# Transformer encoder layer with gated linear attention and top-four mixture of experts

A Trainium2 kernel in Tile, and a series of changes to it. Each change is traced through the code, then its result is given.

The kernel takes 256 tokens of width 1024 through a bidirectional gated linear attention block, a residual with layer norm, a router that picks four of 32 experts, and a second layer norm. The expert loop gathers up to 64 rows per expert with one-hot matmuls, runs the gate-up product, `swiglu` and the down product, and adds the weighted rows into four PSUM banks named `acc` through `scatter`, or through `spill` for the last expert; `overflow` handles experts with more than 64 tokens. Weight chunks stream over the sync queue into 23 ring slots of one buffer each, so a chunk's load waits for the last read of the tile that held its slot before. Short-lived PSUM tiles alternate between two banks through `misc`. Tile orders the engines by the accesses to each tile, and tiles that share a tag pass its slots on in code order.

## The inputs

The reference program's inputs, by name, type and shape:

~~~text
x: float32 [1, 256, 1024]
ln1_g: float32 [1, 1024]
ln1_b: float32 [1, 1024]
ln2_g: float32 [1, 1024]
ln2_b: float32 [1, 1024]
gla_w_in: float32 [1, 1024, 3104]
gla_gate_w2: float32 [1, 2, 16, 512]
gla_gate_b: float32 [1, 2, 512]
gla_norm_g: float32 [1, 256]
gla_w_out: float32 [1, 1024, 1024]
hy_w_in: float32 [0, 1024, 3072]
hy_b_in: float32 [0, 3072]
hy_conv_w: float32 [0, 3, 3072]
hy_conv_b: float32 [0, 3072]
hy_ffn_w1: float32 [0, 33, 64]
hy_ffn_b1: float32 [0, 64]
hy_sin_freq: float32 [0, 2, 64]
hy_ffn_w2: float32 [0, 64, 64]
hy_ffn_b2: float32 [0, 64]
hy_ffn_w3: float32 [0, 64, 4096]
hy_filt_bias: float32 [0, 2, 1024]
hy_w_out: float32 [0, 1024, 1024]
hy_b_out: float32 [0, 1024]
na_w_in: float32 [0, 1024, 3072]
na_b_in: float32 [0, 3072]
na_rpb: float32 [0, 32, 15, 31]
na_w_out: float32 [0, 1024, 1024]
na_b_out: float32 [0, 1024]
moe_router_w: float32 [1, 1024, 32]
moe_router_b: float32 [1, 32]
moe_w_gu: float32 [1, 32, 1024, 2048]
moe_b_gu: float32 [1, 32, 2048]
moe_w_down: float32 [1, 32, 1024, 1024]
moe_b_down: float32 [1, 32, 1024]
~~~

## The kernel

This version passes the check below.

~~~python
import concourse.bass as bass
import concourse.tile as tile
from concourse import mybir
from concourse._compat import with_exitstack
F32 = mybir.dt.float32
BF = mybir.dt.bfloat16
F32R = mybir.dt.float32r
I32 = mybir.dt.int32
U32 = mybir.dt.uint32
U8 = mybir.dt.uint8
AF = mybir.ActivationFunctionType
OP = mybir.AluOpType
AX = mybir.AxisListType
L, D, P = 256, 1024, 128
H, DK, DV = 4, 128, 256
NE, TOPK, CAP = 32, 4, 64
WIN = 3104
ALPHA = 2.0 ** 0.25
NSLOT = 23
NCH = 12
@with_exitstack
def encoder_kernel(ctx, tc, x, ln1_g, ln1_b, ln2_g, ln2_b, w_in, gate_w2, gate_b, norm_g, w_out,
                   router_w, router_b, w_gu, b_gu, w_down, b_down, out):
    nc = tc.nc
    dve, act, pe, pool, sync = nc.vector, nc.scalar, nc.tensor, nc.gpsimd, nc.sync
    ring = ctx.enter_context(tc.tile_pool(name="ring", bufs=1))
    fixed = ctx.enter_context(tc.tile_pool(name="fixed", bufs=1))
    work = ctx.enter_context(tc.tile_pool(name="work", bufs=2))
    psum = ctx.enter_context(tc.tile_pool(name="psum", bufs=1, space=bass.MemoryType.PSUM))
    dpool = ctx.enter_context(tc.tile_pool(name="dpool", bufs=1, space=bass.MemoryType.DRAM))
    ctx.enter_context(tc.manual_schedule())
    def slot(i, name, shape=(P, 2048), dt=F32):
        return ring.tile(list(shape), dt, name=name, tag=f"s{i}")
    def keep(shape, name, dt=F32, tag=None):
        return fixed.tile(list(shape), dt, name=name, **({"tag": tag} if tag else {}))
    def bank(i, name, shape=(P, 512), dt=F32):
        return psum.tile(list(shape), dt, name=name, tag=f"b{i}")
    def dram(t, off, ap):
        return bass.AP(tensor=t.tensor, offset=t.offset + off, ap=ap)
    def mm(o, l, r, start, stop):
        pe.matmul(o, l, r, start=start, stop=stop, skip_group_check=True)
    def mm3(o, lh, ll, rh, rl, start, stop):
        mm(o, lh, rh, start, False)
        mm(o, lh, rl, False, False)
        mm(o, ll, rh, False, stop)
    def cleave(src, hi, lo, eng):
        act.activation(hi, src, AF.Copy)
        eng.tensor_sub(lo, src, hi.bitcast(F32))
    def cleave_w(src, sh, sl, name, eng):
        hi, lo = (slot(i, name + p, (P, 2, 1024), F32R) for i, p in ((sh, "h"), (sl, "l")))
        cleave(src, hi, lo, eng)
        return hi, lo
    def copy(i, o, a):
        if i:
            act.activation(o, a, AF.Copy)
        else:
            dve.tensor_copy(o, a)
    order = [3, 18, 20, 6, 11, 7, 9, 4, 19, 13, 14, 21, 22, 2, 15, 5, 17, 12, 8, 16, 10, 1, 0]
    chunks = {}
    nload = [0]
    def weight(s, name, e, c, last=False):
        if last and c >= 8:
            t = slot(s, name, (P, 4, 512))
            h, j = divmod(c - 8, 2)
            n = 1 + (c == 11)
            for i in range(n):
                m = 4 // n
                sync.dma_start(t[:, i * m:(i + 1) * m, :],
                               dram(w_down, e * D * D + (j * 4 + i * m) * P * D + h * 512,
                                    [[D, P], [P * D, m], [1, 512]]))
            return t
        if c < 8:
            t = slot(s, name, (P, 2 * D))
            src = dram(w_gu, 0, [[2 * D, P], [1, 2 * D]])
            o = c * P * 2 * D
            big = D * 2 * D
        else:
            t = slot(s, name, (P, 2, D))
            src = dram(w_down, 0, [[D, P], [P * D, 2], [1, D]])
            o = (c - 8) * 2 * P * D
            big = D * D
        src = bass.AP(tensor=src.tensor, offset=src.offset + o + e * big, ap=[list(a) for a in src.ap])
        sync.dma_start(t, src)
        return t
    def next_slot():
        order.append(order.pop(0))
        return order[-1]
    late = {}
    def load_next():
        i = nload[0]
        if i == NCH * (NE - 5) and "ln2" not in late:
            if "rows" in late:
                late["ln2"] = slot(order.pop(0), "ln2", (P, 2, D))
                return
            late["rows"] = rows = slot(order.pop(0), "rows", (2, D))
            act.dma_start(rows[0:1], dram(ln2_g, 0, [[D, 1], [1, D]]))
            act.dma_start(rows[1:2], dram(ln2_b, 0, [[D, 1], [1, D]]))
        elif i < NCH * NE:
            chunks[i] = weight(next_slot(), f"w{i}", i // NCH, i % NCH, i // NCH == NE - 1)
            nload[0] += 1
    xs = slot(0, "xs", (P, 2, D))
    for t in range(2):
        for c in range(2):
            sync.dma_start(xs[:, t, c * 512:(c + 1) * 512], dram(x, t * P * D + c * 512, [[D, P], [1, 512]]))
    mis = slot(1, "mis")
    wgl = mis[:, 0:256].rearrange("p (k c) -> p k c", k=8)
    rw = mis[:, 256:512].rearrange("p (k c) -> p k c", k=8)
    ngb = mis[:, 768:1024]
    glow = mis[:33, 1024:1280]
    rbb = mis[:, 1536:1568]
    sum10 = mis[:, 1632:1696]
    lnT = keep((P, 16), "lnT")
    lnr = mis[:16, 1712:1840]
    sync.dma_start(wgl, dram(w_in, 3072, [[WIN, P], [P * WIN, 8], [1, 32]]))
    wgf = keep((P, 256), "wgf")
    wg = wgf.rearrange("p (k c) -> p k c", k=8)
    gT = wgf[:NE, :]
    c10 = keep((P, 2 * NE), "c10")
    sg = keep((P, 3, D), "sg", tag="xp")
    w2p = sg[:33, 2, :].rearrange("p (d c) -> p d c", d=2)
    pool.memset(w2p, 0.0)
    pool.memset(glow[32:33], 1.0)
    for d in range(2):
        act.dma_start(w2p[d * 16:(d + 1) * 16, d, :], dram(gate_w2, d * 16 * 512, [[512, 16], [1, 512]]))
    act.dma_start(w2p[32:33], dram(gate_b, 0, [[1024, 1], [512, 2], [1, 512]]))
    def load_in(ss, col, name):
        ts = []
        for c in range(4):
            t = slot(ss[c], f"{name}{c}", (P, 2, 1024))
            sync.dma_start(t, dram(w_in, 2 * c * P * WIN + col, [[WIN, P], [P * WIN, 2], [1, 1024]]))
            ts.append(t)
        return ts
    wqk = load_in((2, 3, 4, 5), 0, "wqk")
    sync.dma_start(ngb, dram(norm_g, 0, [[0, P], [1, DV]]))
    sync.dma_start(rw, dram(router_w, 0, [[NE, P], [P * NE, 8], [1, NE]]))
    sync.dma_start(rbb, dram(router_b, 0, [[0, P], [1, NE]]))
    sync.dma_start(lnr[0:8], dram(ln1_g, 0, [[P, 8], [1, P]]))
    sync.dma_start(lnr[8:16], dram(ln1_b, 0, [[P, 8], [1, P]]))
    wv = load_in((6, 7, 8, 9), 1024, "wv")
    ints = slot(19, "ints", (P, 10, P), I32)
    ji, jp, xor = (ints[:, i, :] for i in range(3))
    pool.iota(ji, pattern=[[1, P]], base=0, channel_multiplier=0)
    pool.iota(jp, pattern=[[0, P]], base=0, channel_multiplier=1)
    ident = keep((P, P), "ident")
    dve.tensor_tensor(ident, ji, jp, op=OP.is_equal)
    dve.tensor_tensor(xor, ji, jp, op=OP.bitwise_xor)
    alphai = work.tile([P, P], F32, name="alphai", tag="w")
    dve.tensor_scalar(alphai, ident, ALPHA, None, op0=OP.mult)
    tri = keep((P, P), "tri", BF)
    dve.tensor_tensor(tri, jp, ji, op=OP.is_lt)
    masks = keep((P, 7, P), "masks", U8, tag="wT")
    for i in range(7):
        mk = ints[:, 3 + i, :]
        dve.tensor_scalar(mk, xor, 1 << i, None, op0=OP.bitwise_and)
        pool.tensor_copy(masks[:, i, :], mk)
    ones = keep((P, P), "ones", BF)
    pool.memset(ones, 1.0)
    onesf = keep((P, P), "onesf")
    pool.memset(onesf, 1.0)
    iota32 = keep((P, NE), "iota32", U32)
    pool.iota(iota32, pattern=[[1, NE]], base=0, channel_multiplier=0)
    slots2 = keep((P, 2, CAP), "slots2")
    pool.iota(slots2, pattern=[[0, 2], [1, CAP]], base=1, channel_multiplier=0,
              allow_small_or_imprecise_dtypes=True)
    sel = keep((96, NE), "sel", BF)
    for r in range(3):
        dve.tensor_copy(sel[r * 32:(r + 1) * 32, :], ident[r * 32:(r + 1) * 32, r * 32:(r + 1) * 32])
    eps = keep((P, 2), "eps")
    pool.memset(eps[:, 0:1], 1e-6)
    pool.memset(eps[:, 1:2], 1e-5)
    dummy = keep((P, 1), "dummy")
    def preload(f):
        act.activation(dummy, eps[:, 0:1], f)
    wgs = slot(21, "wgs", (P, 2, 8, 32), F32R)
    wgs = (wgs[:, 0], wgs[:, 1])
    xT = (slot(10, "xTh", (P, 8, L), F32R), slot(22, "xTl", (P, 8, L), F32R))
    n = 0
    for t in range(2):
        for kk in range(2):
            pb = bank(n % 4, "pxT")
            for k in range(4):
                pe.transpose(pb[:, k * P:(k + 1) * P], xs[:, t, (kk * 4 + k) * P:(kk * 4 + k + 1) * P], ident)
            hi, lo = (v[:, kk * 4:kk * 4 + 4, t * P:(t + 1) * P] for v in xT)
            cleave(pb.rearrange("p (k t) -> p k t", k=4), hi, lo, dve)
            n += 1
            if n == 1:
                cleave(wgl, wgs[0], wgs[1], pool)
    pg = bank(4, "pglow")
    for k in range(8):
        mm3(pg[:32, :L], wgs[0][:, k, :], wgs[1][:, k, :], xT[0][:, k, :], xT[1][:, k, :], k == 0, k == 7)
    dve.tensor_copy(glow[:32], pg[:32, :L])
    wqk[0] = cleave_w(wqk[0], 16, 19, "wqk0", pool)
    A = slot(11, "A", (P, 2, H, L))
    na = slot(12, "na", (P, 4, 512))
    av = A.rearrange("p d (a h) t -> p (d a) (h t)", a=2)
    def gate_logits():
        for i in range(4):
            d, hh = divmod(i, 2)
            pb = bank(i, "plog")
            for h in range(2):
                hd = hh * 2 + h
                mm(pb[:, h * L:(h + 1) * L], w2p[:, d, hd * DK:(hd + 1) * DK], glow, True, True)
            dve.tensor_scalar(av[:, i, :], pb, 0.0, None, op0=OP.min)
            dve.scalar_tensor_tensor(na[:, i, :], av[:, i, :], 2.0, pb, op0=OP.mult, op1=OP.subtract)
        wqk[1] = cleave_w(wqk[1], 17, 2, "wqk1", dve)
        for i in range(4):
            act.activation(na[:, i, :], na[:, i, :], AF.Exp)
            if i == 1:
                wqk[2] = cleave_w(wqk[2], 18, 3, "wqk2", pool)
        wqk[3] = cleave_w(wqk[3], 20, 4, "wqk3", dve)
        for i in range(4):
            act.activation(na[:, i, :], na[:, i, :], AF.Ln, bias=1.0)
            dve.tensor_sub(av[:, i, :], av[:, i, :], na[:, i, :])
        for i in range(4):
            act.activation(av[:, i, :], av[:, i, :], AF.Exp, scale=1.0 / 16.0)
    QT = slot(13, "QT", (P, 2, H, L))
    KT = slot(14, "KT", (P, 2, H, L))
    KQ = slot(15, "KQ", (P, 2, H, L))
    scale = DK ** -0.5
    gate_logits()
    pqk = [bank(4 + h, "pqk") for h in range(H)]
    for c in range(4):
        hi, lo = wqk[c]
        for h in range(H):
            for j in range(2):
                cs = slice(j * 512 + h * DK, j * 512 + (h + 1) * DK)
                for kk in range(2):
                    k = 2 * c + kk
                    mm3(pqk[h][:, j * L:(j + 1) * L], hi[:, kk, cs], lo[:, kk, cs], xT[0][:, k, :], xT[1][:, k, :],
                        j == 0 and k == 0, k == 7)
        if c == 1:
            pt = bank(0, "plnT")
            pe.transpose(pt[:, :16], lnr, ident[:16, :16])
            dve.tensor_copy(lnT, pt[:, :16])
            dve.tensor_mul(wg, rw, lnT[:, 0:8][:, :, None].to_broadcast([P, 8, NE]))
            dve.tensor_reduce(sum10[:, :NE], wg.rearrange("p k e -> p e k"), axis=AX.X, op=OP.add)
            dve.tensor_mul(rw, rw, lnT[:, 8:16][:, :, None].to_broadcast([P, 8, NE]))
            dve.tensor_reduce(sum10[:, NE:], rw.rearrange("p k e -> p e k"), axis=AX.X, op=OP.add)
        if c == 2:
            pt = bank(1, "pc10")
            mm(pt[:, :64], onesf, sum10, True, True)
            dve.tensor_copy(c10, pt[:, :64])
            dve.tensor_add(c10[:, NE:], c10[:, NE:], rbb)
    steps = []
    def step(eng):
        i = len(steps)
        t = slot((16, 5, 17)[i % 3], f"step{i}", (P, 2, 1024), F32R)
        cleave((wv + wog)[i // 2][:, i % 2, :], t[:, 0], t[:, 1], eng)
        steps.append(t)
    wog = []
    step(dve)
    step(dve)
    for h in range(H):
        pb = pqk[h]
        act.activation(KQ[:, 1, h, :], pb[:, :L], AF.Copy, scale=scale)
        act.activation(KQ[:, 0, h, :], pb[:, L:], AF.Copy)
        dve.tensor_copy(KT[:, 0, h, :], pb[:, L:])
        pool.tensor_copy(KT[:, 1, h, :], KQ[:, 0, h, :])
        for j, d in ((0, 1), (1, 0)):
            dve.tensor_mul(QT[:, j, h, :], KQ[:, 1, h, :], A[:, d, h, :])
    step(dve)
    wog = load_in((19, 21, 2, 12), 2048, "wog")
    bg = slot(4, "bg", (96, 2 * D))
    bp = keep((96, 2 * D), "bp", BF)
    for r in range(3):
        sync.dma_start(bg[r * 32:(r + 1) * 32, :], dram(b_gu, 0, [[2 * D, NE], [1, 2 * D]]))
    for _ in range(4):
        load_next()
    bias_rows = [slice(64, 96), slice(32, 64), slice(64, 96)]
    def bias_sub(i):
        q = bias_rows[i]
        pool.tensor_sub(bg[q], bg[q], bp[q])
    def bias_copy(i):
        q = bias_rows[i]
        act.activation(bp[q], bg[q], AF.Copy)
    vob = (0, 1, 6, 7)
    pvo = {}
    def proj(i):
        k = i % 8
        hi, lo = steps[i][:, 0], steps[i][:, 1]
        for b in range(4):
            t, nn = divmod(b, 2)
            cs = slice(nn * 512, (nn + 1) * 512)
            ts = slice(t * P, (t + 1) * P)
            if k == 0:
                pvo[b] = bank(vob[b], "pvo")
            pb = pvo[b]
            mm3(pb, xT[0][:, k, ts], xT[1][:, k, ts], hi[:, cs], lo[:, cs], k == 0, k == 7)
            if i == 7:
                act.activation(vv[0][:, t, cs], pb, AF.Copy)
            elif i == 15:
                sgs = sg[:, t, cs]
                act.activation(sgs, pb, AF.Sigmoid)
                dve.tensor_mul(sgs, sgs, pb)
                pool.tensor_mul(sgs.rearrange("p (h v) -> p h v", h=2),
                                sgs.rearrange("p (h v) -> p h v", h=2),
                                ngb[:, None, :].to_broadcast([P, 2, DV]))
    AT = [keep((P, H, 2, P), f"AT{i}", tag=f"sw{i}") for i in range(2)]
    TT = [A, sg[:, 2, :].rearrange("p (d h m) -> p d h m", d=2, h=H)]
    tts = keep((P, D), "tts", tag="ya")
    off = 0
    for lev in range(2, 8):
        w = 2 * H * (L >> lev)
        TT.append(tts[:, off:off + w].rearrange("p (d h m) -> p d h m", d=2, h=H))
        off += w
    def qview(h, half, b):
        base = QT[:, 0, h, half * P:(half + 1) * P]
        ap = [list(base.ap[0]), [2 * b, P // (2 * b)], [H * L + b, 2]]
        if b > 1:
            ap.append([1, b])
        return bass.AP(tensor=base.tensor, offset=base.offset, ap=ap)
    scb = {}
    def score_level(lev):
        for hh in range(2):
            pb = bank(2 + (2 * (lev + 1) + hh) % 4, "psc")
            scb[lev, hh] = pb
            for h in range(2):
                hd = hh * 2 + h
                for half in range(2):
                    o = pb[:, (h * 2 + half) * P:(h * 2 + half + 1) * P]
                    kk = KQ[:, 0, hd, half * P:(half + 1) * P]
                    mm(o, kk, KQ[:, 1, hd, half * P:(half + 1) * P] if lev < 0 else qview(hd, half, 1 << lev),
                       True, True)
    def score_store(lev):
        for hh in range(2):
            dst = AT[0][:, hh * 2:hh * 2 + 2].rearrange("p h a t -> p (h a) t")
            src = scb[lev, hh].rearrange("p (a t) -> p a t", a=4)
            if lev < 0:
                dve.tensor_copy(dst, src)
            else:
                dve.copy_predicated(dst, masks[:, lev:lev + 1, :].to_broadcast([P, 4, P]), src)
    def advance(lev):
        b = 1 << lev
        tv = TT[lev].rearrange("p d h (m s) -> p d (h m) s", s=2)
        g = H * L // (2 * b)
        def decay(T, j, s, d):
            v = T[:, j].rearrange("p h (m s r) -> p (h m) s r", s=2, r=b)[:, :, s, :]
            dve.tensor_mul(v, v, tv[:, d, :, 1 - s:2 - s].to_broadcast([P, g, b]))
        for j in range(2):
            decay(KT, j, j, j)
        if lev < 6:
            for j in range(2):
                kv, kc = (T.rearrange("p h (m s r) -> p (h m) s r", s=2, r=2 * b)[:, :, j, :]
                          for T in (KT[:, j], KQ[:, 0]))
                act.activation(kc, kv, AF.Copy)
        decay(QT, 1, 1, 0)
        decay(QT, 0, 0, 1)
        t2 = TT[lev + 1].rearrange("p d h m -> p d (h m)")
        dve.tensor_mul(t2, tv[:, :, :, 0], tv[:, :, :, 1])
        score_store(lev)
    wo = []
    def load_wo(s):
        c = len(wo)
        t = slot(s, f"wo{c}", (P, 4, 512))
        sync.dma_start(t, dram(w_out, (c % 2) * 4 * P * D + (c // 2) * 512, [[D, P], [P * D, 4], [1, 512]]))
        wo.append(t)
    wos = []
    def step_wo(s, eng):
        i = len(wos)
        t = slot(s, f"wos{i}", (P, 2, 2, 512), F32R)
        cleave(wo[i // 2][:, i % 2 * 2:i % 2 * 2 + 2, :], t[:, 0], t[:, 1], eng)
        wos.append(t)
    vv = []
    score_level(-1)
    score_store(-1)
    for lev in range(7):
        score_level(lev)
        advance(lev)
        if lev == 0:
            load_next()
        proj(2 * lev)
        step(dve)
        if lev == 1:
            bias_copy(0)
            bias_sub(2)
        proj(2 * lev + 1)
        if lev < 6:
            step(dve)
        if lev == 0:
            act.activation(bp, bg, AF.Copy)
            bias_sub(0)
            bias_sub(1)
        elif lev < 3:
            bias_copy(lev)
        if lev == 1:
            vv.append(slot(8, "vv", (P, 2, D)))
        elif lev == 4:
            load_wo(21)
        elif lev == 5:
            load_wo(2)
        elif lev < 6:
            load_next()
            if lev == 2:
                load_next()
    step_wo(5, pool)
    load_wo(15)
    for jt in range(2):
        pb = bank(2 + jt, "poff")
        for h in range(H):
            js, is_ = slice(jt * P, (jt + 1) * P), slice((1 - jt) * P, (2 - jt) * P)
            mm(pb[:, h * P:(h + 1) * P], KT[:, jt, h, js], QT[:, 1 - jt, h, is_], True, True)
        copy(jt, AT[1][:, :, jt, :], pb.rearrange("p (h t) -> p h t", h=H))
    load_next()
    load_next()
    preload(AF.Sigmoid)
    proj(14)
    load_wo(12)
    step_wo(17, pool)
    proj(15)
    preload(AF.Sqrt)
    ss = work.tile([P, 2, H], F32, name="ss", bufs=1)
    rstd = work.tile([P, 2, H], F32, name="rstd", bufs=1)
    o2 = sg
    junk = keep((P, DV), "junk", tag="ya")
    o2T = [slot(i, f"o2T{i}", (P, 2, 4, L), F32R) for i in (8, 1)]
    po = {}
    def values(t, hh):
        pb = bank(4 - t * 2 + hh, "po")
        hs = slice(hh * 2, hh * 2 + 2)
        for h in range(2):
            hd = hh * 2 + h
            for jt in range(2):
                lhs = AT[0][:, hd, t, :] if jt == t else AT[1][:, hd, jt, :]
                mm(pb[:, h * DV:(h + 1) * DV], lhs, vv[0][:, jt, hd * DV:(hd + 1) * DV], jt == 0, jt == 1)
        for h in range(2):
            hd = hh * 2 + h
            act.activation(junk, pb[:, h * DV:(h + 1) * DV], AF.Square, accum_out=ss[:, t, hd:hd + 1])
        act.activation(rstd[:, t, hs], ss[:, t, hs], AF.Sqrt, scale=1.0 / DV, bias=eps[:, 0:1])
        dve.reciprocal(rstd[:, t, hs], rstd[:, t, hs])
        for h in range(2):
            hd = hh * 2 + h
            cs = slice(hd * DV, (hd + 1) * DV)
            dve.scalar_tensor_tensor(o2[:, t, cs], pb[:, h * DV:(h + 1) * DV], rstd[:, t, hd:hd + 1], sg[:, t, cs],
                                     op0=OP.mult, op1=OP.mult)
    def turn_o(t, kk):
        pb = bank(6 + kk, "poT")
        for k in range(4):
            kb = kk * 4 + k
            pe.transpose(pb[:, k * P:(k + 1) * P], o2[:, t, kb * P:(kb + 1) * P], ident)
        hi, lo = (o2T[kk][:, i, :, t * P:(t + 1) * P] for i in range(2))
        cleave(pb.rearrange("p (k t) -> p k t", k=4), hi, lo, dve)
    values(0, 0)
    step_wo(16, dve)
    values(0, 1)
    values(1, 0)
    turn_o(0, 0)
    turn_o(0, 1)
    step_wo(10, dve)
    values(1, 1)
    zT = keep((P, 8, P), "zT", tag="sw0")
    ln1 = (keep((P, D), "ln1g", tag="sw1"), keep((P, D), "ln1b", tag="ya"))
    act.dma_start(ln1[0], dram(ln1_g, 0, [[0, P], [1, D]]))
    act.dma_start(ln1[1], dram(ln1_b, 0, [[0, P], [1, D]]))
    ph = {}
    def out_proj(t, nn, k0=0, k1=8):
        if k0 == 0:
            ph[t, nn] = bank(((0, 1), (2, 3))[t][nn], "ph")
        for k in range(k0, k1):
            w = wos[nn * 4 + k // 2][:, :, k % 2, :]
            o = o2T[k // 4][:, :, k % 4, t * P:(t + 1) * P]
            mm3(ph[t, nn], o[:, 0], o[:, 1], w[:, 0], w[:, 1], k == 0, k == 7)
    xp = keep((P, 2, 3, D), "xp", BF, tag="xp")
    lnst = work.tile([P, 2, 2, 6], F32, name="lnst", bufs=1)
    mv = work.tile([P, 2, 2], F32, name="mv", bufs=1)
    rs = work.tile([P, 2], F32, name="rs", bufs=1)
    sd = work.tile([P, 2], F32, name="sd", bufs=1)
    posp = keep((P, 2, NE), "posp")
    gate = keep((P, 2, NE), "gate")
    mask = keep((P, 2, NE), "mask", BF)
    eqs = keep((P, 2, TOPK, NE), "eqs", tag="wT")
    dfs = work.tile([P, 2, TOPK], F32, name="dfs", bufs=1)
    exs = work.tile([P, 2, TOPK], F32, name="exs", bufs=1)
    sm = work.tile([P, 2], F32, name="sm", bufs=1)
    lg = work.tile([P, 2, NE], F32, name="lg", bufs=1)
    pl = []
    def residual(t, nn, n=1):
        w = 512 // n
        for i in range(n):
            cs = slice(nn * 512 + i * w, nn * 512 + (i + 1) * w)
            dve.scalar_tensor_tensor(xs[:, t, cs], xs[:, t, cs], ALPHA, ph[t, nn][:, i * w:(i + 1) * w],
                                     op0=OP.mult, op1=OP.add)
        dve.bn_stats(lnst[:, t, nn, :], xs[:, t, nn * 512:(nn + 1) * 512])
    def turn_z(t, nn, n=1):
        pb = bank(6 + nn, "pzT")
        for i in range(n):
            ks = range(i * 4 // n, (i + 1) * 4 // n)
            for k in ks:
                kb = nn * 4 + k
                pe.transpose(pb[:, k * P:(k + 1) * P], xs[:, t, kb * P:(kb + 1) * P], ident)
            act.activation(zT[:, nn * 4 + ks[0]:nn * 4 + ks[-1] + 1, :],
                           pb[:, ks[0] * P:(ks[-1] + 1) * P].rearrange("p (k t) -> p k t", k=len(ks)), AF.Copy)
    def stats(t):
        dve.bn_aggr(mv[:, t, :], lnst[:, t])
        act.activation(sd[:, t:t + 1], mv[:, t, 1:2], AF.Sqrt, bias=eps[:, 1:2])
        dve.tensor_scalar(lg[:, t, :], c10[:, :NE], mv[:, t, 0:1], None, op0=OP.mult)
    def inverse(t):
        dve.reciprocal(rs[:, t:t + 1], sd[:, t:t + 1])
        dve.scalar_tensor_tensor(lg[:, t, :], c10[:, NE:], sd[:, t:t + 1], lg[:, t, :], op0=OP.mult, op1=OP.subtract)
    def router(t, k0, k1):
        if not pl:
            pl.append(bank(0, "plg"))
        if t and len(pl) == 1:
            pl.append(bank(2, "plg"))
        for k in range(k0, k1):
            mm(pl[t][:, :NE], zT[:, k, :], wg[:, k, :], k == 0, k == 7)
    def normed(t, nn, nb=None):
        cs = slice(nn * 512, (nn + 1) * 512)
        if nb is None:
            dve.tensor_scalar(xs[:, t, cs], xs[:, t, cs], mv[:, t, 0:1], rs[:, t:t + 1], op0=OP.subtract, op1=OP.mult)
        else:
            act.activation(xs[:, t, cs], xs[:, t, cs], AF.Identity, scale=rs[:, t:t + 1], bias=nb)
    def first_part(t, nn):
        cs = slice(nn * 512, (nn + 1) * 512)
        act.activation(xp[:, t, 0, cs], xs[:, t, cs], AF.Copy)
    rests = [keep((P, D), "rest", tag="bdn"), zT.rearrange("p k t -> p (k t)")]
    def part(t, nn, i, eng=pool):
        cs = slice(nn * 512, (nn + 1) * 512)
        rest = rests[t][:, cs]
        if i == 0:
            eng.tensor_sub(rest, xs[:, t, cs], xp[:, t, 0, cs])
        elif i == 1:
            act.activation(xp[:, t, 1, cs], rest, AF.Copy)
        else:
            eng.tensor_sub(xp[:, t, 2, cs], rest, xp[:, t, 1, cs])
    mx = work.tile([P, 2, 8], F32, name="mx", bufs=1)
    mi = work.tile([P, 2, 8], U32, name="mi", bufs=1)
    oh0 = work.tile([P, 2, CAP], BF, name="oh")
    pp = []
    def top(t):
        dve.tensor_add(lg[:, t, :], lg[:, t, :], pl[t][:, :NE])
        dve.max(mx[:, t, :], lg[:, t, :])
        dve.max_index(mi[:, t, :], mx[:, t, :], lg[:, t, :])
        dve.tensor_tensor(eqs[:, t], iota32[:, None, :].to_broadcast([P, TOPK, NE]),
                          mi[:, t, :TOPK, None].to_broadcast([P, TOPK, NE]), op=OP.is_equal)
        with nc.allow_low_precision(reason="0 or 1"):
            dve.tensor_reduce(mask[:, t, :], eqs[:, t].rearrange("p k e -> p e k"), axis=AX.X, op=OP.add)
        if t == 0:
            pp.append(bank(1, "ppos"))
            mm(pp[0][:, :NE], tri, mask[:, 0, :], True, True)
            mm(pp[0][:, NE:2 * NE], ones, mask[:, 0, :], False, False)
        else:
            mm(pp[0][:, NE:2 * NE], tri, mask[:, 1, :], False, True)
    def places():
        dve.scalar_tensor_tensor(posp.rearrange("p t e -> p (t e)"), pp[0][:, :2 * NE], 1.0,
                                 mask.rearrange("p t e -> p (t e)"), op0=OP.add, op1=OP.mult)
        dve.tensor_tensor(oh0, slots2, posp[:, :, 0:1].to_broadcast([P, 2, CAP]), op=OP.is_equal)
    px0 = []
    def gather0(i):
        if not px0:
            px0.extend(bank(6 + kk, "pxg") for kk in range(2))
        for kk in range(2):
            for t in range(2):
                for k in range(4):
                    mm(px0[kk][:, k * CAP:(k + 1) * CAP], xp[:, t, i, (kk * 4 + k) * P:(kk * 4 + k + 1) * P],
                       oh0[:, t, :], t == 0 and i == 0 and k == 0, t == 1 and i == 2)
    def gates():
        dve.tensor_sub(dfs, mx[:, :, :TOPK], mx[:, :, 0:1].to_broadcast([P, 2, TOPK]))
        for t in range(2):
            act.activation(exs[:, t], dfs[:, t], AF.Exp, scale=rs[:, t:t + 1], accum_out=sm[:, t:t + 1])
        dve.reciprocal(sm, sm)
        dve.tensor_mul(exs, exs, sm[:, :, None].to_broadcast([P, 2, TOPK]))
        for t in range(2):
            dve.tensor_mul(eqs[:, t], eqs[:, t], exs[:, t, :, None].to_broadcast([P, TOPK, NE]))
        dve.tensor_reduce(gate, eqs.rearrange("p t k e -> p t e k"), axis=AX.X, op=OP.add)
    def bias_mm(pgl, e):
        for c in range(4):
            mm(pgl[c // 2][(c % 2) * 64:(c % 2) * 64 + 64, :], sel[:, e:e + 1].to_broadcast([96, CAP]),
               bp[:, c * 512:(c + 1) * 512], True, False)
    acc = {}
    def start_acc(t, nn):
        acc[t * 2 + nn] = bank(t * 2 + nn, "acc")
        mm(acc[t * 2 + nn], alphai, rests[0][:, nn * 512:(nn + 1) * 512], True, False)
    def affine(t, nn):
        cs = slice(nn * 512, (nn + 1) * 512)
        r = rests[0][:, cs]
        dve.tensor_add(r, xp[:, t, 0, cs], xp[:, t, 1, cs])
        dve.tensor_add(r, r, xp[:, t, 2, cs])
        dve.tensor_mul(r, r, ln1[0][:, cs])
        dve.tensor_add(r, r, ln1[1][:, cs])
    out_proj(0, 0, 0, 4)
    turn_o(1, 0)
    turn_o(1, 1)
    out_proj(0, 0, 4, 6)
    out_proj(1, 0, 0, 2)
    step_wo(5, pool)
    out_proj(1, 0, 2, 4)
    step_wo(17, dve)
    out_proj(1, 0, 4, 6)
    step_wo(16, dve)
    out_proj(0, 0, 6, 8)
    residual(0, 0)
    out_proj(1, 0, 6, 8)
    residual(1, 0)
    step_wo(10, pool)
    out_proj(0, 1, 0, 2)
    turn_z(0, 0)
    out_proj(1, 1, 0, 2)
    router(0, 0, 4)
    out_proj(0, 1, 2, 4)
    turn_z(1, 0)
    out_proj(1, 1, 2, 4)
    router(1, 0, 4)
    out_proj(0, 1, 4, 8)
    residual(0, 1)
    stats(0)
    out_proj(1, 1, 4, 6)
    turn_z(0, 1)
    inverse(0)
    normed(0, 0)
    first_part(0, 0)
    part(0, 0, 0)
    normed(0, 1)
    first_part(0, 1)
    part(0, 1, 0)
    out_proj(1, 1, 6, 8)
    residual(1, 1, 2)
    router(0, 4, 8)
    turn_z(1, 1, 2)
    stats(1)
    pgu0 = [bank(4 + i, f"pgu{i}") for i in range(2)]
    bias_mm(pgu0, 0)
    router(1, 4, 8)
    part(0, 0, 1)
    part(0, 0, 2)
    part(0, 1, 1)
    top(0)
    inverse(1)
    nb1 = work.tile([P, 1], F32, name="nb1", bufs=1)
    dve.scalar_tensor_tensor(nb1, mv[:, 1, 0:1], -1.0, rs[:, 1:2], op0=OP.mult, op1=OP.mult)
    normed(1, 0)
    normed(1, 1, nb1)
    first_part(1, 0)
    first_part(1, 1)
    part(1, 0, 0)
    top(1)
    places()
    part(1, 1, 0, dve)
    part(0, 1, 2)
    part(1, 0, 1)
    part(1, 1, 1)
    part(1, 0, 2, dve)
    part(1, 1, 2, dve)
    for i in range(3):
        gather0(i)
    sx = keep((P, 2, 512), "sx", tag="sw0")
    xgf = sx[:, 0, :]
    xg = xgf.rearrange("p (k s) -> p k s", k=8)
    tmp = {}
    def open_tiles():
        tmp["g"] = keep((P, 2, 512), "gl", tag="sw1")
        tmp["ya"] = keep((P, 2, 512), "ya", tag="ya")
        tmp["bdn"] = keep((NE, D), "bdn", tag="bdn")
        act.dma_start(tmp["bdn"], dram(b_down, 0, [[D, NE], [1, D]]))
    wT = keep((P, L), "wT", tag="wT")
    turn = [0]
    def misc(name):
        turn[0] ^= 1
        return bank(6 + turn[0], name)
    def scaled(pbs, xg):
        for h in range(2):
            o, i = xg[:, h * 4:h * 4 + 4, :], pbs[h].rearrange("p (k s) -> p k s", k=4)
            g, b = (lnT[:, j * 8 + h * 4:j * 8 + h * 4 + 4][:, :, None].to_broadcast([P, 4, CAP]) for j in range(2))
            dve.tensor_mul(o, i, g)
            dve.tensor_add(o, o, b)
    def gather(pcol, xg):
        oh = work.tile([P, 2, CAP], BF, name="oh")
        for t in range(2):
            dve.tensor_scalar(oh[:, t, :], slots2[:, 0, :], pcol(t), None, op0=OP.is_equal)
        pb = misc("pxg")
        for k in range(8):
            for i in range(6):
                mm(pb[:, k * CAP:(k + 1) * CAP], xp[:, i // 3, i % 3, k * P:(k + 1) * P], oh[:, i // 3, :],
                   i == 0, i == 5)
        return lambda: scaled((pb[:, :4 * CAP], pb[:, 4 * CAP:]), xg)
    def combine_w(pcol, gcol):
        pb = misc("pW")
        for t in range(2):
            w = work.tile([P, 2, CAP], F32, name="w", tag="w")
            dve.tensor_scalar(w, slots2, pcol(t), gcol(t), op0=OP.is_equal, op1=OP.mult)
            pe.transpose(pb[:, t * P:(t + 1) * P], w.rearrange("p a s -> p (a s)"), ident)
        return lambda: act.activation(wT, pb[:, :L], AF.Copy)
    def first_product(chunk, xg, pgl, bias, after=None, between=None):
        if not pgl:
            pgl = [bank(4 + i, f"pgu{i}") for i in range(2)]
            bias(pgl)
        for k in range(8):
            w = chunk(k)
            for c in range(4):
                mm(pgl[c // 2][(c % 2) * 64:(c % 2) * 64 + 64, :], xg[:, k, :], w[:, c * 512:(c + 1) * 512],
                   False, k == 7)
            if after:
                after()
            if between:
                between(k)
        return pgl
    def swiglu(pgl, fill, post=()):
        g, l, s, aT = tmp["g"][:, 0, :], tmp["g"][:, 1, :], sx[:, 1, :], tmp["ya"][:, 1, :]
        dve.tensor_scalar(g, pgl[0], 7.0, None, op0=OP.min)
        act.activation(s, g, AF.Sigmoid, scale=1.702)
        dve.tensor_scalar(l, pgl[1], 7.0, -7.0, op0=OP.min, op1=OP.max)
        dve.scalar_tensor_tensor(l, l, 1.0, g, op0=OP.add, op1=OP.mult)
        for f in fill:
            f()
        pb = misc("paT")
        for c in range(4):
            if c % 2 == 0:
                cs = slice(c * P, (c + 2) * P)
                dve.tensor_mul(s[:, cs], l[:, cs], s[:, cs])
            pe.transpose(pb[:, c * P:(c + 1) * P], s[:, c * P:(c + 1) * P], ident)
        act.activation(aT, pb, AF.Copy)
        for f in post:
            f()
    def second_product(chunk, after=None):
        y, aT = tmp["ya"][:, 0, :], tmp["ya"][:, 1, :]
        py = misc("py")
        for c in range(4):
            w = chunk(8 + c)
            for j in range(2):
                kk = 2 * c + j
                a0 = (kk % 4) * P + (kk // 4) * CAP
                for h in range(2):
                    mm(py[h * 64:(h + 1) * 64, :], aT[:, a0:a0 + CAP], w[:, j, h * 512:(h + 1) * 512],
                       kk == 0, kk == 7)
            if after:
                after()
        act.activation(y, py, AF.Copy)
    def last_expert(pgl, chunk, after):
        g, l, s, aT = tmp["g"][:, 0, :], tmp["g"][:, 1, :], sx[:, 1, :], tmp["ya"][:, 1, :]
        ys = (tmp["ya"][:, 0, :], xgf)
        pb = misc("paT")
        py = {}
        def turn(i):
            h = slice(i * 256, (i + 1) * 256)
            dve.tensor_scalar(g[:, h], pgl[0][:, h], 7.0, None, op0=OP.min)
            act.activation(s[:, h], g[:, h], AF.Sigmoid, scale=1.702)
            dve.tensor_scalar(l[:, h], pgl[1][:, h], 7.0, -7.0, op0=OP.min, op1=OP.max)
            dve.scalar_tensor_tensor(l[:, h], l[:, h], 1.0, g[:, h], op0=OP.add, op1=OP.mult)
            dve.tensor_mul(s[:, h], l[:, h], s[:, h])
            for c in (2 * i, 2 * i + 1):
                pe.transpose(pb[:, c * P:(c + 1) * P], s[:, c * P:(c + 1) * P], ident)
            act.activation(aT[:, h], pb[:, h], AF.Copy)
        def quarter(h, c, i):
            w = chunk(8 + 2 * h + c)
            for j in (2 * i, 2 * i + 1):
                a0 = j * P + c * CAP
                mm(py[h][(j % 2) * 64:(j % 2) * 64 + 64, :], aT[:, a0:a0 + CAP], w[:, j, :],
                   c == 0 and i == 0, c == 1 and i == 1)
        def spill(h):
            for t in range(2):
                mm(acc[t * 2 + h], wT[:, t * P:(t + 1) * P], ys[h], False, True)
            after(h)
        turn(0)
        py[0] = misc("py")
        quarter(0, 0, 0)
        turn(1)
        preload(AF.Sqrt)
        quarter(0, 1, 0)
        quarter(0, 0, 1)
        quarter(0, 1, 1)
        act.activation(ys[0], py[0], AF.Copy)
        py[1] = misc("py")
        quarter(1, 0, 0)
        quarter(1, 0, 1)
        spill(0)
        quarter(1, 1, 0)
        quarter(1, 1, 1)
        act.activation(ys[1], py[1], AF.Copy)
        spill(1)
    def scatter(last=False):
        y = tmp["ya"][:, 0, :]
        for t in range(2):
            for h in range(2):
                mm(acc[t * 2 + h], wT[h * 64:(h + 1) * 64, t * P:(t + 1) * P], y[h * 64:(h + 1) * 64, :], False, last)
    def pcol(e):
        return lambda t: posp[:, t, e:e + 1]
    def gcol(e):
        return lambda t: gate[:, t, e:e + 1]
    while nload[0] < NSLOT:
        load_next()
    scaled([pb[:, :4 * CAP] for pb in px0], xg)
    cnt = keep((1, 8), "cnt", I32)
    def overflow():
        hold = order[:4]
        many = nc.values_load(cnt[0:1, 0:1], min_val=0, max_val=L)
        with tc.If(many > CAP):
            cols = dpool.tile([2, 2, P, NE], F32, name="cols")
            for j, src in ((0, posp), (1, gate)):
                for t in range(2):
                    sync.dma_start(cols[j, t], src[:, t, :])
            with tc.For_i(0, NE, 1) as e:
                pg = work.tile([P, 2, 2], F32, name="pg", bufs=1)
                row = slot(hold[2], "row", (1, 2 * D))
                with nc.allow_non_contiguous_dma(reason="a column"):
                    for j in range(2):
                        for t in range(2):
                            base = cols[j, t]
                            sync.dma_start(pg[:, j, t:t + 1],
                                           bass.AP(tensor=base.tensor, offset=base.offset + e, ap=[[NE, P], [1, 1]]))
                sync.dma_start(row, bass.AP(tensor=b_gu.tensor, offset=b_gu.offset + e * (2 * D),
                                            ap=[[2 * D, 1], [1, 2 * D]]))
                for r in range(1, L // CAP):
                    dve.tensor_scalar(pg[:, 0, :], pg[:, 0, :], float(CAP), None, op0=OP.subtract)
                    p_, g_ = (lambda t: pg[:, 0, t:t + 1]), (lambda t: pg[:, 1, t:t + 1])
                    xo = slot(hold[3], "xo", (P, 8, CAP))
                    gather(p_, xo)()
                    combine_w(p_, g_)()
                    def chunk(c):
                        return weight(hold[c % 2], f"o{r}_{c}", e, c)
                    def bias_row(pgl):
                        for c in range(4):
                            mm(pgl[c // 2][(c % 2) * 64:(c % 2) * 64 + 64, :], onesf[0:1, :CAP],
                               row[:, c * 512:(c + 1) * 512], True, False)
                    pgl = first_product(chunk, xo, None, bias_row)
                    swiglu(pgl, [])
                    second_product(chunk)
                    scatter()
    e_over = NE - 2
    pending = False
    for e in range(NE):
        fill, post = [], []
        end = e == NE - 1
        def early(k):
            if k == 4:
                combine_w(pcol(e), gcol(e))()
        def first(k):
            if 2 <= k < 6:
                start_acc(*divmod(k - 2, 2))
            if k < 4:
                affine(*divmod(k, 2))
            elif k == 4:
                gates()
                preload(AF.Sigmoid)
        pgl = first_product(lambda c: chunks[NCH * e + c], xg, None if e else pgu0, lambda pgl: bias_mm(pgl, e), load_next,
                            early if end else first if e == 0 else None)
        if end:
            break
        if pending:
            scatter()
        if e == 0:
            open_tiles()
        if e == 1:
            for t in range(2):
                pt = misc("pgT")
                pe.transpose(pt[:NE, :P], gate[:, t, :], ident)
                act.activation(gT[:, t * P:(t + 1) * P], pt[:NE, :P], AF.Copy)
            pc = misc("pcnt")
            for t in range(2):
                mm(pc[:1, :NE], ones[:, :1], mask[:, t, :], t == 0, t == 1)
            cmax = keep((1, 8), "cmax")
            dve.max(cmax, pc[:1, :NE])
            dve.tensor_copy(cnt, cmax)
        if e == 2:
            for t in range(2):
                for nn in range(2):
                    mm(acc[t * 2 + nn], gT[:, t * P:(t + 1) * P], tmp["bdn"][:, nn * 512:(nn + 1) * 512], False, False)
        fill.append(combine_w(pcol(e), gcol(e)))
        post.append(gather(pcol(e + 1), xg))
        swiglu(pgl, fill, post)
        second_product(lambda c: chunks[NCH * e + c], load_next)
        if e == e_over:
            scatter()
            overflow()
        pending = e != e_over
        if e == NE - 3:
            rows, ln2 = late["rows"], late["ln2"]
            for j in range(2):
                for c in range(2):
                    pb = misc("pln2")
                    mm(pb, ident[0:2, j:j + 1].to_broadcast([2, P]), rows[:, c * 512:(c + 1) * 512], True, True)
                    act.activation(ln2[:, j, c * 512:(c + 1) * 512], pb, AF.Copy)
    st2 = work.tile([P, 2, 2, 6], F32, name="st2", bufs=1)
    mv2 = work.tile([P, 2, 2], F32, name="mv2", bufs=1)
    rs2 = work.tile([P, 2], F32, name="rs2", bufs=1)
    nb2 = work.tile([P, 1], F32, name="nb2", bufs=1)
    z = slot(next_slot(), "z", (P, 2, D))
    halves = [slice(0, 512), slice(512, 1024)]
    def stats2(h):
        for t in range(2):
            dve.bn_stats(st2[:, t, h, :], acc[t * 2 + h])
            if h:
                dve.bn_aggr(mv2[:, t, :], st2[:, t])
                act.activation(rs2[:, t:t + 1], mv2[:, t, 1:2], AF.Sqrt, bias=eps[:, 1:2])
    def store(t, a, b):
        sync.dma_start(dram(out, t * P * D + a, [[D, P], [1, b - a]]), z[:, t, a:b])
    def spread(t, h):
        dve.scalar_tensor_tensor(z[:, t, halves[h]], acc[t * 2 + h], mv2[:, t, 0:1], ln2[:, 0, halves[h]],
                                 op0=OP.subtract, op1=OP.mult)
    def shift(t, h):
        dve.scalar_tensor_tensor(z[:, t, halves[h]], z[:, t, halves[h]], rs2[:, t:t + 1], ln2[:, 1, halves[h]],
                                 op0=OP.mult, op1=OP.add)
    last_expert(pgl, lambda c: chunks[NCH * (NE - 1) + c], stats2)
    dve.reciprocal(rs2, rs2)
    dve.scalar_tensor_tensor(nb2, mv2[:, 1, 0:1], -1.0, rs2[:, 1:2], op0=OP.mult, op1=OP.mult)
    zh = z[:, 1, halves[1]]
    act.activation(zh, acc[3], AF.Identity, scale=rs2[:, 1:2], bias=nb2)
    pool.tensor_mul(zh, zh, ln2[:, 0, halves[1]])
    pool.tensor_add(zh, zh, ln2[:, 1, halves[1]])
    for t, h in ((0, 0), (0, 1), (1, 0)):
        spread(t, h)
        shift(t, h)
        store(t, h * 512, h * 512 + 512)
    store(1, 512, D)
_INS = ['x', 'ln1_g', 'ln1_b', 'ln2_g', 'ln2_b', 'gla_w_in', 'gla_gate_w2', 'gla_gate_b', 'gla_norm_g',
        'gla_w_out', 'moe_router_w', 'moe_router_b', 'moe_w_gu', 'moe_b_gu', 'moe_w_down', 'moe_b_down']
_OUT = (1, L, D)
def kernel(**inputs):
    import numpy as _np
    import concourse.bacc as _bacc
    from concourse.bass_utils import run_bass_kernel_spmd as _run
    nc = _bacc.Bacc("TRN2", target_bir_lowering=False, num_devices=1, dynamic_dma_scratch_size=64)
    arrays, args = {}, []
    for name in _INS:
        a = _np.ascontiguousarray(inputs[name])
        arrays[f"in_{name}_dram"] = a
        args.append(nc.dram_tensor(f"in_{name}_dram", a.shape, mybir.dt.from_np(a.dtype), kind="ExternalInput").ap())
    args.append(nc.dram_tensor("out_0_dram", _OUT, F32, kind="ExternalOutput").ap())
    with tile.TileContext(nc) as tc:
        encoder_kernel(tc, *args)
    r = _run(nc, [arrays], core_ids=[0])
    return r.results[0]["out_0_dram"]
~~~

## The check

Each version is built for the chip and then run in the instruction-level simulator with its race detector on. The run must end, and the outputs must be finite and agree with the reference within bounds. A version can fail by a data race (a PSUM bank conflict among them), a semaphore race, a deadlock, NaN or inf, wrong values, a read of memory that it has not written, or a refusal by the build. The simulator fills memory that was never written with NaN and refuses most reads of bytes that still belong to an earlier tile. Tile gives a tile its slot at its first write; tiles of one tag take their slots in the order in which the code first writes them, while other ready work may be reordered; a deadlock over slots is found when the kernel is built.

## Change 1, to the kernel above

~~~diff
--- before.py
+++ after.py
@@ -651,7 +651,7 @@
         tmp["ya"] = keep((P, 2, 512), "ya", tag="ya")
         tmp["bdn"] = keep((NE, D), "bdn", tag="bdn")
         act.dma_start(tmp["bdn"], dram(b_down, 0, [[D, NE], [1, D]]))
-    wT = keep((P, L), "wT", tag="wT")
+    wTs = [keep((P, L), "wT", tag="wT"), wgf]
     turn = [0]
     def misc(name):
         turn[0] ^= 1
@@ -672,7 +672,7 @@
                 mm(pb[:, k * CAP:(k + 1) * CAP], xp[:, i // 3, i % 3, k * P:(k + 1) * P], oh[:, i // 3, :],
                    i == 0, i == 5)
         return lambda: scaled((pb[:, :4 * CAP], pb[:, 4 * CAP:]), xg)
-    def combine_w(pcol, gcol):
+    def combine_w(pcol, gcol, wT):
         pb = misc("pW")
         for t in range(2):
             w = work.tile([P, 2, CAP], F32, name="w", tag="w")
@@ -693,14 +693,12 @@
             if between:
                 between(k)
         return pgl
-    def swiglu(pgl, fill, post=()):
-        g, l, s, aT = tmp["g"][:, 0, :], tmp["g"][:, 1, :], sx[:, 1, :], tmp["ya"][:, 1, :]
+    def swiglu(pgl, aT, post=()):
+        g, l, s = tmp["g"][:, 0, :], tmp["g"][:, 1, :], sx[:, 1, :]
         dve.tensor_scalar(g, pgl[0], 7.0, None, op0=OP.min)
         act.activation(s, g, AF.Sigmoid, scale=1.702)
         dve.tensor_scalar(l, pgl[1], 7.0, -7.0, op0=OP.min, op1=OP.max)
         dve.scalar_tensor_tensor(l, l, 1.0, g, op0=OP.add, op1=OP.mult)
-        for f in fill:
-            f()
         pb = misc("paT")
         for c in range(4):
             if c % 2 == 0:
@@ -710,8 +708,7 @@
         act.activation(aT, pb, AF.Copy)
         for f in post:
             f()
-    def second_product(chunk, after=None):
-        y, aT = tmp["ya"][:, 0, :], tmp["ya"][:, 1, :]
+    def second_product(chunk, y, aT, after=None):
         py = misc("py")
         for c in range(4):
             w = chunk(8 + c)
@@ -747,7 +744,7 @@
                    c == 0 and i == 0, c == 1 and i == 1)
         def spill(h):
             for t in range(2):
-                mm(acc[t * 2 + h], wT[:, t * P:(t + 1) * P], ys[h], False, True)
+                mm(acc[t * 2 + h], wTs[(NE - 1) % 2][:, t * P:(t + 1) * P], ys[h], False, True)
             after(h)
         turn(0)
         py[0] = misc("py")
@@ -766,11 +763,10 @@
         quarter(1, 1, 1)
         act.activation(ys[1], py[1], AF.Copy)
         spill(1)
-    def scatter(last=False):
-        y = tmp["ya"][:, 0, :]
-        for t in range(2):
+    def scatter(wT, y, ts=(0, 1)):
+        for t in ts:
             for h in range(2):
-                mm(acc[t * 2 + h], wT[h * 64:(h + 1) * 64, t * P:(t + 1) * P], y[h * 64:(h + 1) * 64, :], False, last)
+                mm(acc[t * 2 + h], wT[h * 64:(h + 1) * 64, t * P:(t + 1) * P], y[h * 64:(h + 1) * 64, :], False, False)
     def pcol(e):
         return lambda t: posp[:, t, e:e + 1]
     def gcol(e):
@@ -801,9 +797,11 @@
                 for r in range(1, L // CAP):
                     dve.tensor_scalar(pg[:, 0, :], pg[:, 0, :], float(CAP), None, op0=OP.subtract)
                     p_, g_ = (lambda t: pg[:, 0, t:t + 1]), (lambda t: pg[:, 1, t:t + 1])
-                    xo = slot(hold[3], "xo", (P, 8, CAP))
+                    own = slot(hold[3], "own")
+                    xo = own[:, 0:512].rearrange("p (k s) -> p k s", k=8)
+                    yo, ao, wo_ = own[:, 512:1024], own[:, 1024:1536], own[:, 1536:1792]
                     gather(p_, xo)()
-                    combine_w(p_, g_)()
+                    combine_w(p_, g_, wo_)()
                     def chunk(c):
                         return weight(hold[c % 2], f"o{r}_{c}", e, c)
                     def bias_row(pgl):
@@ -811,17 +809,18 @@
                             mm(pgl[c // 2][(c % 2) * 64:(c % 2) * 64 + 64, :], onesf[0:1, :CAP],
                                row[:, c * 512:(c + 1) * 512], True, False)
                     pgl = first_product(chunk, xo, None, bias_row)
-                    swiglu(pgl, [])
-                    second_product(chunk)
-                    scatter()
+                    swiglu(pgl, ao)
+                    second_product(chunk, yo, ao)
+                    scatter(wo_, yo)
     e_over = NE - 2
-    pending = False
     for e in range(NE):
-        fill, post = [], []
+        post = []
         end = e == NE - 1
         def early(k):
+            if k == 3:
+                scatter(wTs[(e - 1) % 2], tmp["ya"][:, 0, :])
             if k == 4:
-                combine_w(pcol(e), gcol(e))()
+                combine_w(pcol(e), gcol(e), wTs[e % 2])()
         def first(k):
             if 2 <= k < 6:
                 start_acc(*divmod(k - 2, 2))
@@ -834,8 +833,6 @@
                             early if end else first if e == 0 else None)
         if end:
             break
-        if pending:
-            scatter()
         if e == 0:
             open_tiles()
         if e == 1:
@@ -853,14 +850,16 @@
             for t in range(2):
                 for nn in range(2):
                     mm(acc[t * 2 + nn], gT[:, t * P:(t + 1) * P], tmp["bdn"][:, nn * 512:(nn + 1) * 512], False, False)
-        fill.append(combine_w(pcol(e), gcol(e)))
-        post.append(gather(pcol(e + 1), xg))
-        swiglu(pgl, fill, post)
-        second_product(lambda c: chunks[NCH * e + c], load_next)
+        combine_w(pcol(e), gcol(e), wTs[e % 2])()
+        take_x = gather(pcol(e + 1), xg)
+        if e:
+            scatter(wTs[(e - 1) % 2], tmp["ya"][:, 0, :], (0,))
+            post.append(lambda: scatter(wTs[(e - 1) % 2], tmp["ya"][:, 0, :], (1,)))
+        post.append(take_x)
+        swiglu(pgl, tmp["ya"][:, 1, :], post)
+        second_product(lambda c: chunks[NCH * e + c], tmp["ya"][:, 0, :], tmp["ya"][:, 1, :], load_next)
         if e == e_over:
-            scatter()
             overflow()
-        pending = e != e_over
         if e == NE - 3:
             rows, ln2 = late["rows"], late["ln2"]
             for j in range(2):
~~~

The change alternates the combine weights between `wT` and `wgf`, postpones each expert's `scatter` into the next expert's iteration, and gives the overflow path its own `own` slot. Two things are to be checked: whether the `y` half of `tmp["ya"]` keeps an expert's rows until its postponed `scatter` has read them, and whether `gT`, a view of `wgf`, holds the transposed gates when the `e == 2` matmuls read it.

Expert `e`'s rows enter `tmp["ya"][:, 0, :]` through `act.activation(y, py, AF.Copy)`, the last line of `second_product`. In iteration `e + 1` the `t = 0` half of the scatter stands ahead of `swiglu`, and the `t = 1` half runs from `post`, inside `swiglu`. The next write of `y` comes in that iteration's `second_product`, ordered behind those four matmuls. For expert 30, `overflow()` keeps its own rows in `own`, and `early` scatters at `k == 3`, before `ys[0]` is written. The rows survive.

`gT` is `wgf[:NE, :]`, rows 0 to 31. At `e == 1` two copies fill its 256 columns with transposed gates. Later in that iteration `combine_w(pcol(e), gcol(e), wTs[e % 2])()` targets `wTs[1]`, which is `wgf`, and overwrites all 128 rows and 256 columns. Nothing reads `gT` in between.

The four matmuls at `e == 2` therefore multiply `tmp["bdn"]` by expert 1's combine weights for slots 1 to 32. No token gets its gated `b_down` sum; a token in slot `r + 1` of expert 1 gets row `r` alone, weighted by its gate for expert 1.

Verdict: it gives wrong values.

Result: the version gave wrong values.

~~~text
output 0 (1, 256, 1024): relative error 3.522e-02 (under 2e-2 is asked for); farthest at (0, 182, 406): 0.6317784786224365 for 0.09913668781518936
~~~

## Change 2, to the kernel above

~~~diff
--- before.py
+++ after.py
@@ -651,7 +651,7 @@
         tmp["ya"] = keep((P, 2, 512), "ya", tag="ya")
         tmp["bdn"] = keep((NE, D), "bdn", tag="bdn")
         act.dma_start(tmp["bdn"], dram(b_down, 0, [[D, NE], [1, D]]))
-    wT = keep((P, L), "wT", tag="wT")
+    wTs = [keep((P, L), "wT", tag="wT"), wgf]
     turn = [0]
     def misc(name):
         turn[0] ^= 1
@@ -672,7 +672,7 @@
                 mm(pb[:, k * CAP:(k + 1) * CAP], xp[:, i // 3, i % 3, k * P:(k + 1) * P], oh[:, i // 3, :],
                    i == 0, i == 5)
         return lambda: scaled((pb[:, :4 * CAP], pb[:, 4 * CAP:]), xg)
-    def combine_w(pcol, gcol):
+    def combine_w(pcol, gcol, wT):
         pb = misc("pW")
         for t in range(2):
             w = work.tile([P, 2, CAP], F32, name="w", tag="w")
@@ -693,14 +693,12 @@
             if between:
                 between(k)
         return pgl
-    def swiglu(pgl, fill, post=()):
-        g, l, s, aT = tmp["g"][:, 0, :], tmp["g"][:, 1, :], sx[:, 1, :], tmp["ya"][:, 1, :]
+    def swiglu(pgl, aT, post=()):
+        g, l, s = tmp["g"][:, 0, :], tmp["g"][:, 1, :], sx[:, 1, :]
         dve.tensor_scalar(g, pgl[0], 7.0, None, op0=OP.min)
         act.activation(s, g, AF.Sigmoid, scale=1.702)
         dve.tensor_scalar(l, pgl[1], 7.0, -7.0, op0=OP.min, op1=OP.max)
         dve.scalar_tensor_tensor(l, l, 1.0, g, op0=OP.add, op1=OP.mult)
-        for f in fill:
-            f()
         pb = misc("paT")
         for c in range(4):
             if c % 2 == 0:
@@ -710,8 +708,7 @@
         act.activation(aT, pb, AF.Copy)
         for f in post:
             f()
-    def second_product(chunk, after=None):
-        y, aT = tmp["ya"][:, 0, :], tmp["ya"][:, 1, :]
+    def second_product(chunk, y, aT, after=None):
         py = misc("py")
         for c in range(4):
             w = chunk(8 + c)
@@ -747,7 +744,7 @@
                    c == 0 and i == 0, c == 1 and i == 1)
         def spill(h):
             for t in range(2):
-                mm(acc[t * 2 + h], wT[:, t * P:(t + 1) * P], ys[h], False, True)
+                mm(acc[t * 2 + h], wTs[(NE - 1) % 2][:, t * P:(t + 1) * P], ys[h], False, True)
             after(h)
         turn(0)
         py[0] = misc("py")
@@ -766,11 +763,10 @@
         quarter(1, 1, 1)
         act.activation(ys[1], py[1], AF.Copy)
         spill(1)
-    def scatter(last=False):
-        y = tmp["ya"][:, 0, :]
-        for t in range(2):
+    def scatter(wT, y, ts=(0, 1)):
+        for t in ts:
             for h in range(2):
-                mm(acc[t * 2 + h], wT[h * 64:(h + 1) * 64, t * P:(t + 1) * P], y[h * 64:(h + 1) * 64, :], False, last)
+                mm(acc[t * 2 + h], wT[h * 64:(h + 1) * 64, t * P:(t + 1) * P], y[h * 64:(h + 1) * 64, :], False, False)
     def pcol(e):
         return lambda t: posp[:, t, e:e + 1]
     def gcol(e):
@@ -801,9 +797,11 @@
                 for r in range(1, L // CAP):
                     dve.tensor_scalar(pg[:, 0, :], pg[:, 0, :], float(CAP), None, op0=OP.subtract)
                     p_, g_ = (lambda t: pg[:, 0, t:t + 1]), (lambda t: pg[:, 1, t:t + 1])
-                    xo = slot(hold[3], "xo", (P, 8, CAP))
+                    own = slot(hold[3], "own")
+                    xo = own[:, 0:512].rearrange("p (k s) -> p k s", k=8)
+                    yo, ao, wo_ = own[:, 512:1024], own[:, 1024:1536], own[:, 1536:1792]
                     gather(p_, xo)()
-                    combine_w(p_, g_)()
+                    combine_w(p_, g_, wo_)()
                     def chunk(c):
                         return weight(hold[c % 2], f"o{r}_{c}", e, c)
                     def bias_row(pgl):
@@ -811,17 +809,18 @@
                             mm(pgl[c // 2][(c % 2) * 64:(c % 2) * 64 + 64, :], onesf[0:1, :CAP],
                                row[:, c * 512:(c + 1) * 512], True, False)
                     pgl = first_product(chunk, xo, None, bias_row)
-                    swiglu(pgl, [])
-                    second_product(chunk)
-                    scatter()
+                    swiglu(pgl, ao)
+                    second_product(chunk, yo, ao)
+                    scatter(wo_, yo)
     e_over = NE - 2
-    pending = False
     for e in range(NE):
-        fill, post = [], []
+        post = []
         end = e == NE - 1
         def early(k):
+            if k == 3:
+                scatter(wTs[(e - 1) % 2], tmp["ya"][:, 0, :])
             if k == 4:
-                combine_w(pcol(e), gcol(e))()
+                combine_w(pcol(e), gcol(e), wTs[e % 2])()
         def first(k):
             if 2 <= k < 6:
                 start_acc(*divmod(k - 2, 2))
@@ -834,33 +833,34 @@
                             early if end else first if e == 0 else None)
         if end:
             break
-        if pending:
-            scatter()
         if e == 0:
             open_tiles()
+        if e == 0:
+            pt = misc("pgT")
+            for t in range(2):
+                pe.transpose(pt[:NE, t * P:(t + 1) * P], gate[:, t, :], ident)
+            act.activation(gT, pt[:NE, :L], AF.Copy)
         if e == 1:
             for t in range(2):
-                pt = misc("pgT")
-                pe.transpose(pt[:NE, :P], gate[:, t, :], ident)
-                act.activation(gT[:, t * P:(t + 1) * P], pt[:NE, :P], AF.Copy)
+                for nn in range(2):
+                    mm(acc[t * 2 + nn], gT[:, t * P:(t + 1) * P], tmp["bdn"][:, nn * 512:(nn + 1) * 512], False, False)
+        if e == 3:
             pc = misc("pcnt")
             for t in range(2):
                 mm(pc[:1, :NE], ones[:, :1], mask[:, t, :], t == 0, t == 1)
             cmax = keep((1, 8), "cmax")
             dve.max(cmax, pc[:1, :NE])
             dve.tensor_copy(cnt, cmax)
-        if e == 2:
-            for t in range(2):
-                for nn in range(2):
-                    mm(acc[t * 2 + nn], gT[:, t * P:(t + 1) * P], tmp["bdn"][:, nn * 512:(nn + 1) * 512], False, False)
-        fill.append(combine_w(pcol(e), gcol(e)))
-        post.append(gather(pcol(e + 1), xg))
-        swiglu(pgl, fill, post)
-        second_product(lambda c: chunks[NCH * e + c], load_next)
+        combine_w(pcol(e), gcol(e), wTs[e % 2])()
+        take_x = gather(pcol(e + 1), xg)
+        if e:
+            scatter(wTs[(e - 1) % 2], tmp["ya"][:, 0, :], (0,))
+            post.append(lambda: scatter(wTs[(e - 1) % 2], tmp["ya"][:, 0, :], (1,)))
+        post.append(take_x)
+        swiglu(pgl, tmp["ya"][:, 1, :], post)
+        second_product(lambda c: chunks[NCH * e + c], tmp["ya"][:, 0, :], tmp["ya"][:, 1, :], load_next)
         if e == e_over:
-            scatter()
             overflow()
-        pending = e != e_over
         if e == NE - 3:
             rows, ln2 = late["rows"], late["ln2"]
             for j in range(2):
~~~

The change alternates combine weights between `wT` and `wgf`, postpones each `scatter` to the next expert, and moves the `gT` transposes, bias matmuls and count to other iterations. Two things are to be checked: whether every read of `gT` comes after its write and before `combine_w` writes `wgf`, and whether each expert's `y` and `wTs` entry stay unchanged until both halves of its `scatter` have read them.

`gates()` fills `gate` at `k == 4` of iteration 0's `first_product`. After that product two transposes fill `pt`, and one copy writes `gT`, rows 0 to 31 of `wgf`, whose router reads as `wg` came before the loop. Iteration 0's `combine_w` writes `wTs[0]`, a different tile. The only reads of `gT`, four matmuls at `e == 1`, stand before that iteration's `combine_w`, the first to write `wTs[1]`, which is `wgf`. Tile orders the write behind the reads of the same bytes.

Iteration `e` writes `wTs[e % 2]`, while `scatter` for expert `e - 1` reads the other entry; the same entry is written again two iterations later. Both scatter halves, one before `swiglu` and one in `post`, precede the `second_product` that rewrites `y`. `overflow()` puts its rows, activations and weights in columns 512 to 1791 of `own`, so expert 30's stay intact. In iteration 31 `early` scatters expert 30 at `k == 3`, before `ys[0]` is written, and `combine_w` at `k == 4` writes `wTs[1]`, last read in iteration 30.

Verdict: it passes the check.

Result: the version passed the check.

## Change 3, on top of change 2

~~~diff
--- before.py
+++ after.py
@@ -852,6 +852,41 @@
             dve.max(cmax, pc[:1, :NE])
             dve.tensor_copy(cnt, cmax)
         combine_w(pcol(e), gcol(e), wTs[e % 2])()
+        def first(k):
+            if 2 <= k < 6:
+                start_acc(*divmod(k - 2, 2))
+            if k < 4:
+                affine(*divmod(k, 2))
+            elif k == 4:
+                gates()
+                preload(AF.Sigmoid)
+        pgl = first_product(lambda c: chunks[NCH * e + c], xg, None if e else pgu0, lambda pgl: bias_mm(pgl, e), load_next,
+                            early if end else first if e == 0 else None)
+        if end:
+            break
+        if e == 0:
+            open_tiles()
+        if e == 0:
+            pt = misc("pgT")
+            for t in range(2):
+                pe.transpose(pt[:NE, t * P:(t + 1) * P], gate[:, t, :], ident)
+            act.activation(gT, pt[:NE, :L], AF.Copy)
+        if e == 1:
+            for t in range(2):
+                for nn in range(2):
+                    mm(acc[t * 2 + nn], gT[:, t * P:(t + 1) * P], tmp["bdn"][:, nn * 512:(nn + 1) * 512], False, False)
+        if e == 2:
+            pc = misc("pcnt")
+            for t in range(2):
+                mm(pc[:1, :NE], ones[:, :1], mask[:, t, :], t == 0, t == 1)
+            cmax = keep((1, 8), "cmax")
+            dve.max(cmax, pc[:1, :NE])
+            dve.tensor_copy(cnt, cmax)
+        if e == 2:
+            for t in range(2):
+                for nn in range(2):
+                    mm(acc[t * 2 + nn], gT[:, t * P:(t + 1) * P], tmp["bdn"][:, nn * 512:(nn + 1) * 512], False, False)
+        combine_w(pcol(e), gcol(e), wTs[e % 2])()
         take_x = gather(pcol(e + 1), xg)
         if e:
             scatter(wTs[(e - 1) % 2], tmp["ya"][:, 0, :], (0,))
~~~

The change inserts, after `combine_w`, a second copy of the loop body from `first` through `combine_w`, with its count at `e == 2` and an additional bias block there. Two things are to be checked: whether `chunks` still holds expert `e`'s weights when the second `first_product` reads them after `load_next`, and whether `rests[0]` and `ln1[1]` still own their slots when `affine` and `start_acc` run again after `open_tiles`.

The 23 ring slots hold chunks 0 to 22 before the loop. The first pass's eight `load_next` calls ask for the slots of chunks 0 to 7, and each load waits for the old chunk's last read, now in the second pass, so the weights stay. The second pass then asks for `s19`, held by chunk 8 until `second_product`.

`rests[0]` and `ln1[1]` keep tags `bdn` and `ya` through the second `affine` and `start_acc`, which need only VectorE and TensorE. The `bdn` load then passes.

Tag `wT` decides. Its one slot is held by `eqs`. The first `combine_w` ends with a ScalarE copy, the first write of `wTs[0]`. The second `gates()` still multiplies `eqs` by `exs`, made by a ScalarE `AF.Exp` that the code writes after that copy. The kernel is built under `tc.manual_schedule()`, and the Trainium skill, "PSUM — Partial Sum Buffer", calls ScalarE's queue strict FIFO. Copy waits for `eqs`, `eqs` for `Exp`, `Exp` for copy, so chunk 8 stays held too. `pgu0` would also sum its product twice, but the build stops first.

Verdict: it deadlocks.

Result: the version deadlocked.

~~~text
DeadlockException: Deadlock detected!
Tile wT_1351 (needed by I-1477, InstActivation from kernel.py::681) is waiting for a slot of tag 'wT' (without tag= or offset=, a tile's tag is its name) of pool 'fixed' (bufs=1); all of that tag's slots are held by eqs_1059.
Tile w31_1482 (needed by I-1483, InstDMACopy from kernel.py::83) is waiting for a slot of tag 's19' of pool 'ring' (bufs=1); all of that tag's slots are held by w8_761.
If the tiles on a line above must be live at the same time, raise bufs= for their tag or give some of them another tag.
  line 952, in kernel: with tile.TileContext(nc) as tc:
~~~

## Change 4, to the kernel above

~~~diff
--- before.py
+++ after.py
@@ -699,8 +699,6 @@
         act.activation(s, g, AF.Sigmoid, scale=1.702)
         dve.tensor_scalar(l, pgl[1], 7.0, -7.0, op0=OP.min, op1=OP.max)
         dve.scalar_tensor_tensor(l, l, 1.0, g, op0=OP.add, op1=OP.mult)
-        for f in fill:
-            f()
         pb = misc("paT")
         for c in range(4):
             if c % 2 == 0:
~~~

The change deletes the loop in `swiglu` that calls the functions in `fill`, while the main loop still appends the function returned by `combine_w` to that list. Two things are to be checked: whether `wT` holds expert `e`'s combine weights when `scatter` reads it, and whether the `pW` bank's contents have been consumed before `misc` hands that bank to another tile.

`fill.append(combine_w(pcol(e), gcol(e)))` stores the function that emits `act.activation(wT, pb[:, :L], AF.Copy)`. With the loop gone nothing calls it for experts 0 to 30; the remaining direct calls stand in `overflow`, at `e == 30`, and in `early`, at `e == 31`. `pending` is true after iteration 0, so iteration 1 calls `scatter()`, whose matmuls read `wT[h * 64:(h + 1) * 64, t * P:(t + 1) * P]`. Tag `wT` has one slot, shared by `masks`, `eqs` and `wT`. `gates()` last wrote `eqs` there, and `wT` has had no write with which to take the slot over. The matmul reads bytes that still belong to `eqs`, which the simulator refuses. A chip would use the gated one-hots as combine weights.

In iteration 0 `misc` hands out `b7`, `b6`, `b7`, `b6` to `pW`, `pxg`, `paT` and `py`. `pW` receives two transposes and has no reader, so its last access is the second transpose. `paT` then takes `b7` without a slot conflict and overwrites the unread weights. The check fails at iteration 1's `scatter()`.

Verdict: it reads memory that it has not written, or goes out of bounds.

Result: the version read memory that it had not written, or went out of bounds.

~~~text
RuntimeError: Attempt to read data for sbuf tensor wT_1351 (id: 124) accessed memory that's potentially conflicting with
  - eqs_1059 (line 35, id: 109)
~~~
